# A change to a kernel

A Trainium2 kernel in Tile. Each change is traced through the code before it is run; then its result is given, and at the end why.

## The inputs

From the reference program:

~~~python
D_MODEL = 1024
BATCH = 1
SEQ = 256
DEPTH = 2
EPS = 1e-6
BLOCK = 128
MLA_HEADS = 8
MLA_Q_LORA = 256
MLA_KV_LORA = 128
MLA_NOPE = 64
MLA_ROPE = 32
MLA_V = 64
ROPE_BASE = 10000.0
DIL_HEADS = 8
DIL_HEAD_DIM = 64
DIL_PATTERNS = ((128, 1), (512, 4), (2048, 16))
SWA_Q_HEADS = 16
SWA_KV_HEADS = 2
SWA_HEAD_DIM = 64
SWA_WINDOW = 128
D_FF = -(-8 * D_MODEL // (3 * 256)) * 256
N_EVEN = (DEPTH + 1) // 2
N_ODD = DEPTH // 2
MIX_IN_A = MLA_Q_LORA + MLA_KV_LORA + MLA_ROPE
MIX_IN_B = 3 * DIL_HEADS * DIL_HEAD_DIM
MIX_IN = MIX_IN_A + MIX_IN_B
MIX_OUT = MLA_HEADS * MLA_V + DIL_HEADS * DIL_HEAD_DIM
MLA_QK = MLA_NOPE + MLA_ROPE
SWA_QKV = (SWA_Q_HEADS + 2 * SWA_KV_HEADS) * SWA_HEAD_DIM
SWA_OUT = SWA_Q_HEADS * SWA_HEAD_DIM
kernel_name = "hybrid_mla_dilated_swa_sink_trunk"
_drawn_inputs = setup_inputs
def setup_inputs(seed: int = 0) -> dict:
    key = jax.random.key(seed)
    ks = jax.random.split(key, 16)
    f32 = jnp.float32
    def w(k, shape, fan_in):
        return jax.random.normal(k, shape, f32) * (fan_in ** -0.5)
    def gain(k, shape):
        return 1.0 + 0.05 * jax.random.normal(k, shape, f32)
    return {
        "x": jax.random.normal(ks[0], (BATCH, SEQ, D_MODEL), f32),
        "attn_norm": gain(ks[1], (DEPTH, D_MODEL)),
        "ffn_norm": gain(ks[2], (DEPTH, D_MODEL)),
        "final_norm": gain(ks[3], (D_MODEL,)),
        "e_w_in": w(ks[4], (N_EVEN, D_MODEL, MIX_IN), D_MODEL),
        "e_q_norm": gain(ks[5], (N_EVEN, MLA_Q_LORA)),
        "e_kv_norm": gain(ks[6], (N_EVEN, MLA_KV_LORA)),
        "e_w_uq": w(ks[7], (N_EVEN, MLA_Q_LORA, MLA_HEADS * MLA_QK), MLA_Q_LORA),
        "e_w_ukv": w(ks[8], (N_EVEN, MLA_KV_LORA, MLA_HEADS * (MLA_NOPE + MLA_V)), MLA_KV_LORA),
        "e_w_out": w(ks[9], (N_EVEN, MIX_OUT, D_MODEL), MIX_OUT),
        "o_w_qkv": w(ks[10], (N_ODD, D_MODEL, SWA_QKV), D_MODEL),
        "o_sinks": jax.random.normal(ks[11], (N_ODD, SWA_Q_HEADS), f32),
        "o_w_out": w(ks[12], (N_ODD, SWA_OUT, D_MODEL), SWA_OUT),
        "f_w_gate_up": w(ks[13], (DEPTH, D_MODEL, 2 * D_FF), D_MODEL),
        "f_w_down": w(ks[14], (DEPTH, D_FF, D_MODEL), D_FF),
    }
def setup_inputs(seed=0):
    import zlib
    import numpy as np
    out = dict(_drawn_inputs(seed))
    spreads = {}
    factors = {'e_q_norm': 6.919, 'e_kv_norm': 4.24, 'ffn_norm': 2.78, 'o_sinks': 4.382}
    for name, (base, spread) in spreads.items():
        noise = np.random.default_rng([zlib.crc32(name.encode()), seed]).standard_normal(out[name].shape)
        drawn = base * np.exp(spread * noise) if base else spread * noise
        out[name] = __import__('jax').numpy.asarray(drawn.astype(out[name].dtype))
    for name, factor in factors.items():
        out[name] = (out[name] * factor).astype(out[name].dtype)
    return out
~~~

## The kernel

This version passes the check below.

~~~python
import math
from contextlib import ExitStack
import numpy as np
import concourse.bass as bass
import concourse.tile as tile
from concourse import mybir
from concourse._compat import with_exitstack
from concourse.masks import make_identity
F32 = mybir.dt.float32
F32R = mybir.dt.float32r
AF = mybir.ActivationFunctionType
ALU = mybir.AluOpType
P = 128
D = 1024
KT = D // P
S = 256
FF = 2816
NCH = FF // 256
EPS = 1e-6
WARM = 10
BIG = 3.0e38
MLA_SCALE = 1.0 / math.sqrt(96.0)
class Piece:
    def __init__(self, hi, lo, n):
        self.hi, self.lo, self.n = hi, lo, n
    def at(self, kt, a, b):
        return self.hi[:, kt * self.n + a : kt * self.n + b], self.lo[:, kt * self.n + a : kt * self.n + b]
@with_exitstack
def trunk(ctx: ExitStack, tc: tile.TileContext, dr):
    nc = tc.nc
    cpool = ctx.enter_context(tc.tile_pool(name="cpool", bufs=1))
    wpool = ctx.enter_context(tc.tile_pool(name="wpool", bufs=7))
    rpool = ctx.enter_context(tc.tile_pool(name="rpool", bufs=3))
    big = ctx.enter_context(tc.tile_pool(name="big", bufs=22))
    tpool = ctx.enter_context(tc.tile_pool(name="tpool", bufs=2))
    work = ctx.enter_context(tc.tile_pool(name="work", bufs=3))
    small = ctx.enter_context(tc.tile_pool(name="small", bufs=8))
    psum = ctx.enter_context(tc.tile_pool(name="psum", bufs=4, space=bass.MemoryType.PSUM))
    streams = {}
    def fetch(name, parts=1):
        src, n, kts = dr[name]
        u = streams.setdefault(name, [0, []])
        units, _, width = src.shape
        if u[0] >= units:
            return
        raw = rpool.tile([P, 2048], F32, tag="raw", name=f"raw_{name}_{u[0]}")
        per, cut = n * kts, width // parts
        for i in range(parts):
            nc.sync.dma_start(raw[:, i * cut : (i + 1) * cut], src[u[0]][:, i * cut : (i + 1) * cut])
        for i in range(width // per):
            hi = wpool.tile([P, 1024], F32R, tag="wh", name=f"wh_{name}_{u[0]}_{i}")
            lo = wpool.tile([P, 1024], F32R, tag="wl", name=f"wl_{name}_{u[0]}_{i}")
            step = min(per, cut)
            for a in range(0, per, step):
                part = raw[:, i * per + a : i * per + a + step]
                nc.scalar.copy(hi[:, a : a + step], part)
                nc.vector.tensor_sub(lo[:, a : a + step], part, hi[:, a : a + step].bitcast(F32))
            u[1].append(Piece(hi, lo, n))
        u[0] += 1
    def piece(name, i):
        while len(streams.get(name, [0, []])[1]) <= i:
            fetch(name)
        return streams[name][1][i]
    def mm3(out, act, w, first, last):
        (ah, al), (wh, wl) = act, w
        nc.tensor.matmul(out, ah, wh, start=first, stop=False)
        nc.tensor.matmul(out, ah, wl, start=False, stop=False)
        nc.tensor.matmul(out, al, wh, start=False, stop=last)
    def acc(name):
        return psum.tile([P, 512], F32, tag="acc", name=name)
    def att(tag, name):
        return psum.tile([P, 512], F32, tag=tag, bufs=1, name=name)
    turn = [0]
    def any_att(name):
        turn[0] += 1
        return att("tspo"[turn[0] % 4], name)
    def split(src, hi, lo):
        nc.scalar.copy(hi, src)
        nc.vector.tensor_sub(lo, src, hi.bitcast(F32))
    ident = cpool.tile([P, P], F32, tag="ident", name="ident")
    make_identity(nc, ident)
    mhalf = cpool.tile([P, 2], F32, tag="mhalf", name="mhalf")
    nc.gpsimd.memset(mhalf, -0.5)
    warm = cpool.tile([P, 512], mybir.dt.bfloat16, tag="warm", name="warm")
    nc.vector.memset(warm, 0.0)
    pw = acc("warm")
    for i in range(WARM):
        nc.tensor.matmul(pw, warm[:, :P], warm, start=i == 0, stop=i == WARM - 1)
    hT = [[[None] * KT for _ in range(2)] for _ in range(2)]
    def actT(b, kt):
        return hT[b][0][kt], hT[b][1][kt]
    g0 = cpool.tile([P, KT], F32, tag="g0", name="g0")
    nc.scalar.dma_start(g0, dr["g0T"])
    for q in range(4):
        fetch("c", 2 if q == 0 else 1)
        xq = big.tile([P, 512], F32, tag="big", name=f"xT{q}")
        nc.sync.dma_start(xq, dr["xT"][:, q * 512 : (q + 1) * 512])
        hi = tpool.tile([P, 512], F32R, tag="hTh", bufs=4, name=f"xTh{q}")
        lo = tpool.tile([P, 512], F32R, tag="hTl", bufs=4, name=f"xTl{q}")
        for j in range(2):
            kt = 2 * q + j
            sl = slice(j * S, (j + 1) * S)
            src = xq[:, sl]
            nc.scalar.activation(hi[:, sl], src, AF.Copy, scale=g0[:, kt : kt + 1])
            nc.vector.scalar_tensor_tensor(
                out=lo[:, sl], in0=src, scalar=g0[:, kt : kt + 1],
                in1=hi[:, sl].bitcast(F32), op0=ALU.mult, op1=ALU.subtract,
            )
            for b in range(2):
                hT[b][0][kt] = hi[:, j * S + b * P : j * S + (b + 1) * P]
                hT[b][1][kt] = lo[:, j * S + b * P : j * S + (b + 1) * P]
    pc = [acc(f"c{b}") for b in range(2)]
    for kt in range(KT):
        for b in range(2):
            mm3(pc[b][:, :416], actT(b, kt), piece("c", kt // 2).at(kt % 2, 0, 416), kt == 0, kt == KT - 1)
    fetch("b", 2)
    fetch("b", 2)
    h = [cpool.tile([P, D], F32, tag=f"h{b}", name=f"h{b}") for b in range(2)]
    for b in range(2):
        nc.sync.dma_start(h[b], dr["x"][b * P : (b + 1) * P, :])
    gqkv = cpool.tile([P, 384], F32, tag="gqkv", name="gqkv")
    nc.sync.dma_start(gqkv, dr["gqkv"])
    def rsqrt_eps(ms, name):
        w = ms.shape[1]
        r = small.tile([P, w], F32, tag="rstd", bufs=12, name=f"rstd_{name}")
        nc.vector.tensor_scalar_add(ms, ms, EPS)
        nc.gpsimd.tensor_tensor(out=r, in0=ms, in1=mhalf[:, :w], op=ALU.pow)
        return r
    def mean_squares(src, scale, dst, name):
        junk = work.tile([P, src.shape[1]], mybir.dt.bfloat16, tag="junk", bufs=1, name=f"junk_{name}")
        nc.scalar.activation(junk, src, AF.Square, scale=scale, accum_out=dst)
    def row_rstd(b, name):
        ms = small.tile([P, 1], F32, tag="ss", name=f"ss_{name}{b}")
        mean_squares(h[b], 1.0 / 32.0, ms, f"{name}{b}")
        return rsqrt_eps(ms, f"{name}{b}")
    rstd = [row_rstd(b, "n0") for b in range(2)]
    rope = cpool.tile([P, 2, 3, 64], F32, tag="rope", name="rope")
    mask = cpool.tile([P, S], F32, tag="mask", name="mask")
    fetch("uq")
    fetch("ukv")
    nc.sync.dma_start(rope, dr["rope"].rearrange("p (b t f) -> p b t f", b=2, t=3))
    nc.sync.dma_start(mask, dr["mask"])
    cT, kr = [], []
    for b in range(2):
        sc = small.tile([P, 2], F32, tag="sc", bufs=2, name=f"sc{b}")
        for j, n in enumerate((256, 128)):
            nc.vector.tensor_scalar_mul(sc[:, j : j + 1], rstd[b], 1.0 / math.sqrt(n))
        ms = small.tile([P, 2], F32, tag="ss2", name=f"ssc{b}")
        mean_squares(pc[b][:, 0:256], sc[:, 0:1], ms[:, 0:1], f"cq{b}")
        mean_squares(pc[b][:, 256:384], sc[:, 1:2], ms[:, 1:2], f"ckv{b}")
        r = rsqrt_eps(ms, f"c{b}")
        r2 = small.tile([P, 2], F32, tag="r2", bufs=2, name=f"r2{b}")
        nc.vector.tensor_scalar_mul(r2, r, rstd[b])
        cg = big.tile([P, 512], F32, tag="big", name=f"cg{b}")
        for j, (a, e) in enumerate(((0, 256), (256, 384))):
            nc.vector.scalar_tensor_tensor(
                out=cg[:, a:e], in0=pc[b][:, a:e], scalar=r2[:, j : j + 1], in1=gqkv[:, a:e],
                op0=ALU.mult, op1=ALU.mult,
            )
        c = small.tile([P, 32], F32, tag="krn", bufs=2, name=f"krn{b}")
        nc.scalar.activation(c, pc[b][:, 384:416], AF.Copy, scale=rstd[b])
        pt = any_att(f"cT{b}")
        for j in range(3):
            nc.tensor.transpose(pt[:, j * P : (j + 1) * P], cg[:, j * P : (j + 1) * P], ident)
        hi = big.tile([P, 512], F32R, tag="big", name=f"cTh{b}")
        lo = big.tile([P, 512], F32R, tag="big", name=f"cTl{b}")
        split(pt[:, :384], hi[:, :384], lo[:, :384])
        cT.append((hi, lo))
        krb = small.tile([P, 32], F32, tag="kr", bufs=2, name=f"kr{b}")
        t = [small.tile([P, 16], F32, tag="krt", bufs=4, name=f"krt{b}{i}") for i in range(2)]
        cos, nsin, sin = (rope[:, b, i, 0:16] for i in range(3))
        x1, x2 = c[:, 0:16], c[:, 16:32]
        nc.gpsimd.tensor_mul(krb[:, 0:16], x1, cos)
        nc.gpsimd.tensor_mul(krb[:, 16:32], x2, cos)
        nc.gpsimd.tensor_mul(t[0], x2, nsin)
        nc.gpsimd.tensor_mul(t[1], x1, sin)
        nc.gpsimd.tensor_add(krb[:, 0:16], krb[:, 0:16], t[0])
        nc.gpsimd.tensor_add(krb[:, 16:32], krb[:, 16:32], t[1])
        kr.append(krb)
    def ckt(b, kt):
        return cT[b][0][:, kt * P : (kt + 1) * P], cT[b][1][:, kt * P : (kt + 1) * P]
    def project(wname, base, per, groups, out, scale, name):
        jobs = []
        for j in groups:
            hold = {}
            def job(j, q, b, hold):
                if q == 0 and b == 0:
                    hold["p"] = [acc(f"{name}{j}{i}") for i in range(2)]
                for i in range(per):
                    kt = per * q + i
                    mm3(hold["p"][b], actT(b, kt), piece(wname, base(j) + q).at(i, 0, 512), kt == 0, kt == KT - 1)
                if q == KT // per - 1:
                    t = big.tile([P, 512], F32, tag="big", name=f"{name}s{j}{b}")
                    nc.scalar.activation(t, hold["p"][b], AF.Copy, scale=scale[b])
                    out[j][b] = t
            for q in range(KT // per):
                for b in range(2):
                    jobs.append(lambda j=j, q=q, b=b, hold=hold: job(j, q, b, hold))
        return jobs
    qkvB = [[None, None] for _ in range(3)]
    bjobs = project("b", lambda j: 4 * j, 2, range(3), qkvB, rstd, "b")
    for f in bjobs[:8]:
        f()
    qA = [[None, None], [None, None]]
    kA = [[None, None], [None, None]]
    vA = [None, None]
    for b in range(2):
        for half in range(2):
            pq = acc(f"pq{b}{half}")
            for kt in range(2):
                mm3(pq[:, :384], ckt(b, kt), piece("uq", kt).at(0, half * 384, (half + 1) * 384), kt == 0, kt == 1)
            t = big.tile([P, 512], F32, tag="big", name=f"qA{b}{half}")
            qA[b][half] = t[:, :384].rearrange("p (h f) -> p h f", f=96)
            nc.scalar.copy(t[:, :384], pq[:, :384])
            r = qA[b][half]
            x1, x2 = r[:, :, 64:80], r[:, :, 80:96]
            cos, nsin, sin = (rope[:, b, i, :].rearrange("p (h f) -> p h f", f=16) for i in range(3))
            tt = [work.tile([P, 4, 16], F32, tag="ropet", bufs=4, name=f"ropet{b}{half}{i}") for i in range(2)]
            nc.gpsimd.tensor_mul(tt[0], x2, nsin)
            nc.gpsimd.tensor_mul(tt[1], x1, sin)
            nc.gpsimd.tensor_mul(x1, x1, cos)
            nc.gpsimd.tensor_mul(x2, x2, cos)
            nc.gpsimd.tensor_add(x1, x1, tt[0])
            nc.gpsimd.tensor_add(x2, x2, tt[1])
        pk = acc(f"pk{b}")
        mm3(pk, ckt(b, 2), piece("ukv", 0).at(0, 0, 512), True, True)
        for half in range(2):
            t = big.tile([P, 512], F32, tag="big", name=f"kA{b}{half}")
            kA[b][half] = t[:, :384].rearrange("p (h f) -> p h f", f=96)
            nc.scalar.copy(
                kA[b][half][:, :, 0:64],
                pk[:, half * 256 : (half + 1) * 256].rearrange("p (h f) -> p h f", f=64),
            )
            nc.gpsimd.tensor_copy(kA[b][half][:, :, 64:96], kr[b].unsqueeze(1).to_broadcast([P, 4, 32]))
        pv = acc(f"pv{b}")
        mm3(pv, ckt(b, 2), piece("ukv", 0).at(0, 512, 1024), True, True)
        vA[b] = big.tile([P, 512], F32, tag="big", name=f"vA{b}")
        nc.scalar.copy(vA[b], pv)
    class Head:
        def __init__(self, name, rows, turnq, v, bias, scale, sink):
            self.name, self.rows, self.turnq, self.v = name, rows, turnq, v
            self.bias, self.scale, self.sink = bias, scale, sink
        def scores(self):
            qk, r, name = self.turnq["qk"], self.rows, self.name
            qT, kT = qk[r, 0:256], qk[r, 256:512]
            ps = att("s", f"s_{name}")
            nc.tensor.matmul(ps[:, 0:128], qT[:, 0:128], kT[:, 0:128], start=True, stop=True)
            nc.tensor.matmul(ps[:, 128:384], qT[:, 128:256], kT, start=True, stop=True)
            sn = work.tile([P, 386], F32, tag="sn", bufs=3, name=f"sn_{name}")
            e = work.tile([P, 386], F32, tag="e", bufs=4, name=f"e_{name}")
            nm = small.tile([P, 2], F32, tag="nm", name=f"nm_{name}")
            sm = small.tile([P, 2], F32, tag="sm", name=f"sm_{name}")
            rs = small.tile([P, 2], F32, tag="rs", name=f"rs_{name}")
            bias, sink = self.bias(), self.sink
            w = 0
            if sink is not None:
                nc.gpsimd.tensor_copy(sn[:, 128:130], sink.to_broadcast([P, 2]))
                w = 1
            for b, (pa, pe, a, ba) in enumerate(((0, 128, 0, 128), (128, 384, 130, 0))):
                nc.vector.tensor_tensor_reduce(
                    out=sn[:, a : a + pe - pa], in0=ps[:, pa:pe], in1=bias[:, ba:256], op0=ALU.add, op1=ALU.min,
                    scale=-self.scale, scalar=BIG if sink is None else sink, accum_out=nm[:, b : b + 1],
                )
                x, y = ((0, 128 + w), (130 - w, 386))[b]
                nc.scalar.activation(
                    e[:, x:y], sn[:, x:y], AF.Exp, bias=nm[:, b : b + 1], scale=-1.0, accum_out=sm[:, b : b + 1]
                )
            nc.vector.reciprocal(rs, sm)
            for b, (x, y) in enumerate(((0, 128), (130, 386))):
                nc.gpsimd.tensor_scalar(
                    out=e[:, x:y], in0=e[:, x:y], scalar1=rs[:, b : b + 1], scalar2=1.0, op0=ALU.mult, op1=ALU.mult
                )
            self.e = e
        def turn_p(self):
            pp = att("p", f"pT_{self.name}")
            for j, a in enumerate((0, 130, 258)):
                nc.tensor.transpose(pp[:, j * P : (j + 1) * P], self.e[:, a : a + P], ident)
            self.pT = work.tile([P, 384], F32, tag="pT", bufs=3, name=f"pTs_{self.name}")
            nc.scalar.copy(self.pT[:, 0:192], pp[:, 0:192])
            nc.vector.tensor_copy(self.pT[:, 192:384], pp[:, 192:384])
        def values(self, po, row):
            o, pT = po[row : row + 64, 0:256], self.pT
            nc.tensor.matmul(o, self.v(0), pT[:, 0:256], start=True, stop=False)
            nc.tensor.matmul(o[:, 128:256], self.v(1), pT[:, 256:384], start=False, stop=True)
    oT = [None] * 8
    def oact(b, kt):
        return oT[kt][:, b * P : (b + 1) * P], oT[kt][:, 256 + b * P : 256 + (b + 1) * P]
    def turn_qk(parts, d, store, name):
        pt = att("t", f"qkT_{name}")
        for j, t in enumerate(parts()):
            nc.tensor.transpose(pt[:d, j * P : (j + 1) * P], t, ident)
        qk = work.tile([P, 512], F32, tag="qk", bufs=3, name=f"qk_{name}")
        nc.vector.tensor_copy(qk[:d, 0:256], pt[:d, 0:256])
        nc.scalar.copy(qk[:d, 256:512], pt[:d, 256:512])
        store["qk"] = qk
    def attention(turns, heads, kt0, fill):
        n = len(heads)
        total = len(fill)
        def run(share):
            want = total - int(round(total * min(1.0, share)))
            while len(fill) > want:
                fill.pop(0)()
        def turn_of(i):
            if i < n and turns[i] is not None:
                turns[i]()
        po, step = None, 1.0 / (n + 2)
        def finish(i):
            nonlocal po
            if not 0 <= i < n:
                return
            if i % 2 == 0:
                po = att("o", f"o_{heads[i].name}")
            heads[i].values(po, 64 * (i % 2))
            if i % 2 == 1:
                o = big.tile([P, 512], F32R, tag="big", name=f"oT_{heads[i].name}")
                split(po[:, 0:256], o[:, 0:256], o[:, 256:512])
                oT[kt0 + i // 2] = o
        turn_of(0)
        turn_of(1)
        for i in range(-2, n + 1):
            t = (i + 2) * step
            if i + 2 < n:
                heads[i + 2].scores()
            run(t + step / 3)
            if 0 <= i < n:
                heads[i].turn_p()
            if i + 3 > 1:
                turn_of(i + 3)
            run(t + 2 * step / 3)
            finish(i - 1)
            run(t + step)
    turns, heads = [], []
    for i in range(8):
        st = {}
        half, k = i // 4, i % 4
        turns.append(lambda half=half, k=k, st=st, i=i: turn_qk(
            lambda: [t[half][:, k, :] for t in (qA[0], qA[1], kA[0], kA[1])], 96, st, f"a{i}"))
        heads.append(Head(
            f"a{i}", slice(0, 96), st, lambda b, i=i: vA[b][:, i * 64 : i * 64 + 64], lambda: mask, MLA_SCALE, None))
    attention(turns, heads, 0, bjobs[8:])
    biases = {}
    def bias_of(i):
        if i // 2 not in biases:
            t = work.tile([P, 2, 256], F32, tag="bias", bufs=3, name=f"bias{i // 2}")
            nc.sync.dma_start(t, dr["bias"][i // 2].rearrange("p (h f) -> p h f", f=256))
            biases[i // 2] = t
        return biases[i // 2][:, i % 2, :]
    def pairs(n, q, kd, v, bias0, sinks, name):
        turns, heads = [], []
        for i in range(n):
            if i % 2 == 0:
                st = {}
                turns.append(lambda i=i, st=st: turn_qk(
                    lambda: [q(i // 2, 0), q(i // 2, 1), kd(i // 2, 0), kd(i // 2, 1)], P, st, f"{name}{i}"))
            else:
                turns.append(None)
            r = slice(64 * (i % 2), 64 * (i % 2) + 64)
            heads.append(Head(
                f"{name}{i}", r, st, lambda b, i=i: v(i, b), lambda i=i: bias_of(bias0 + i), 0.125,
                None if sinks is None else sinks[:, i : i + 1]))
        return turns, heads
    class OutProj:
        def __init__(self, wname, name):
            self.w, self.name, self.po, self.done = wname, name, None, 0
        def one(self, kt, b):
            if self.po is None:
                self.po = [[acc(f"{self.name}{b}{n}") for n in range(2)] for b in range(2)]
            for n in range(2):
                self.mm(kt, b, n)
        def mm(self, kt, b, n):
            w = piece(self.w, kt).at(0, n * 512, n * 512 + 512)
            mm3(self.po[b][n], oact(b, kt), w, kt == 0, kt == 7)
        def jobs(self, kts):
            return [lambda kt=kt, b=b: self.one(kt, b) for kt in kts for b in range(2)]
        def finish(self, kts, g):
            for b in range(2):
                for n in range(2):
                    for kt in kts:
                        self.mm(kt, b, n)
                    new_h(b, self.po[b][n], n, g, self.name)
    out0 = OutProj("wo0", "p0")
    turns, heads = pairs(
        8, lambda p, b: qkvB[0][b][:, p * P : (p + 1) * P], lambda p, b: qkvB[1][b][:, p * P : (p + 1) * P],
        lambda i, b: vB_(i, b), 0, None, "b")
    def vB_(i, b):
        return qkvB[2][b][:, i * 64 : i * 64 + 64]
    attention(turns, heads, 4, out0.jobs(range(4)))
    def gain(i):
        t = tpool.tile([P, D], F32, tag="gain", name=f"gain{i}")
        nc.sync.dma_start(t, dr["gains"][i])
        return t
    def new_h(b, po, n, g, name):
        sl = slice(n * 512, (n + 1) * 512)
        nc.vector.tensor_add(h[b][:, sl], po, h[b][:, sl])
        hg = work.tile([P, 512], F32, tag="hg", bufs=3, name=f"hg_{name}{b}{n}")
        nc.vector.tensor_mul(hg, h[b][:, sl], g[:, sl])
        pt = any_att(f"hT_{name}{b}{n}")
        for j in range(4):
            nc.tensor.transpose(pt[:, j * P : (j + 1) * P], hg[:, j * P : (j + 1) * P], ident)
        hi = tpool.tile([P, 512], F32R, tag="hTh", bufs=4, name=f"hTh_{name}{b}{n}")
        lo = tpool.tile([P, 512], F32R, tag="hTl", bufs=4, name=f"hTl_{name}{b}{n}")
        split(pt, hi, lo)
        for j in range(4):
            hT[b][0][4 * n + j] = hi[:, j * P : (j + 1) * P]
            hT[b][1][4 * n + j] = lo[:, j * P : (j + 1) * P]
    def ffn(layer, finish, name):
        rs = [row_rstd(b, name) for b in range(2)]
        fT = []
        gu = f"gu{layer}"
        parts = {}
        def turn_f(ch):
            fs = parts[ch]
            pt = any_att(f"{name}fT{ch}")
            for b in range(2):
                for j in range(2):
                    nc.tensor.transpose(
                        pt[:, (2 * j + b) * P : (2 * j + b + 1) * P], fs[b][:, j * P : (j + 1) * P], ident
                    )
            hi = big.tile([P, 512], F32R, tag="big", name=f"{name}fTh{ch}")
            lo = big.tile([P, 512], F32R, tag="big", name=f"{name}fTl{ch}")
            split(pt, hi, lo)
            fT.append((hi, lo))
        for ch in range(NCH):
            pg = [acc(f"{name}g{ch}{b}") for b in range(2)]
            order = [(b, kt) for b in range(2) for kt in range(KT)] if ch == 0 else [
                (b, 2 * q + j) for q in range(4) for b in range(2) for j in range(2)
            ]
            for i, (b, kt) in enumerate(order):
                mm3(pg[b], actT(b, kt), piece(gu, 4 * ch + kt // 2).at(kt % 2, 0, 512), kt == 0, kt == KT - 1)
                if i == 7 and ch:
                    turn_f(ch - 1)
            fs = []
            for b in range(2):
                sl = work.tile([P, 256], F32, tag="silu", bufs=2, name=f"{name}s{ch}{b}")
                nc.scalar.activation(sl, pg[b][:, 0:256], AF.Silu, scale=rs[b])
                f = work.tile([P, 256], F32, tag="f", bufs=4, name=f"{name}f{ch}{b}")
                nc.vector.scalar_tensor_tensor(
                    out=f, in0=pg[b][:, 256:512], scalar=rs[b], in1=sl, op0=ALU.mult, op1=ALU.mult
                )
                fs.append(f)
            parts[ch] = fs
        def fact(b, kt):
            a = (2 * (kt % 2) + b) * P
            return tuple(t[:, a : a + P] for t in fT[kt // 2])
        pd = [[acc(f"{name}d{b}{n}") for n in range(2)] for b in range(2)]
        nk, last = 2 * NCH, 4
        dn = f"dn{layer}"
        for kt in range(nk - last):
            for b in range(2):
                for n in range(2):
                    mm3(pd[b][n], fact(b, kt), piece(dn, kt).at(0, n * 512, n * 512 + 512), kt == 0, False)
            if kt == 1:
                turn_f(NCH - 1)
        for b in range(2):
            for n in range(2):
                for kt in range(nk - last, nk):
                    mm3(pd[b][n], fact(b, kt), piece(dn, kt).at(0, n * 512, n * 512 + 512), False, kt == nk - 1)
                finish(b, n, pd[b][n])
    g = gain(0)
    out0.finish(range(4, 8), g)
    g1 = gain(1)
    ffn(0, lambda b, n, po: new_h(b, po, n, g1, "f0"), "f0")
    rstd1 = [row_rstd(b, "n1") for b in range(2)]
    nsink = cpool.tile([P, 16], F32, tag="nsink", name="nsink")
    sinks = cpool.tile([P, 16], F32, tag="sinks", name="sinks")
    nc.sync.dma_start(sinks, dr["sinks"])
    nc.vector.tensor_scalar_mul(nsink, sinks, -1.0)
    pkv = [acc(f"kv{b}") for b in range(2)]
    for b in range(2):
        for kt in range(KT):
            mm3(pkv[b][:, :256], actT(b, kt), piece("kv", kt // 4).at(kt % 4, 0, 256), kt == 0, kt == KT - 1)
    kd, vC = [], []
    for b in range(2):
        t = big.tile([P, 512], F32, tag="big", name=f"kvC{b}")
        for i in range(2):
            nc.scalar.activation(
                t[:, i * P : (i + 1) * P].rearrange("p (r f) -> p r f", f=64),
                pkv[b][:, i * 64 : i * 64 + 64].unsqueeze(1).to_broadcast([P, 2, 64]),
                AF.Copy, scale=rstd1[b],
            )
        nc.scalar.activation(t[:, 256:384], pkv[b][:, 128:256], AF.Copy, scale=rstd1[b])
        kd.append(t)
        vC.append(t)
    qC = [[None, None], [None, None]]
    for f in project("qc", lambda j: 4 * j, 2, [0], qC, rstd1, "qC"):
        f()
    out1 = OutProj("wo1", "p1")
    turns, heads = pairs(
        16, lambda p, b: qC[p // 4][b][:, (p % 4) * P : (p % 4 + 1) * P],
        lambda p, b: kd[b][:, (p // 4) * P : (p // 4 + 1) * P],
        lambda i, b: vC[b][:, 256 + 64 * (i // 8) : 256 + 64 * (i // 8) + 64], 8, nsink, "c")
    attention(turns[:8], heads[:8], 0, project("qc", lambda j: 4 * j, 2, [1], qC, rstd1, "qC"))
    attention(turns[8:], heads[8:], 4, out1.jobs(range(4)))
    g = gain(2)
    out1.finish(range(4, 8), g)
    gf = gain(3)
    ssf = [small.tile([P, 2], F32, tag="ssf", bufs=2, name=f"ssf{b}") for b in range(2)]
    def finish(b, n, po):
        sl = slice(n * 512, (n + 1) * 512)
        nc.vector.tensor_add(h[b][:, sl], po, h[b][:, sl])
        mean_squares(h[b][:, sl], 1.0 / 32.0, ssf[b][:, n : n + 1], f"fin{b}{n}")
        if n == 1:
            tot = small.tile([P, 1], F32, tag="ss", name=f"tot{b}")
            nc.vector.tensor_add(tot, ssf[b][:, 0:1], ssf[b][:, 1:2])
            r = rsqrt_eps(tot, f"fin{b}")
            for m in range(2):
                s2 = slice(m * 512, (m + 1) * 512)
                o = work.tile([P, 512], F32, tag="hg", bufs=3, name=f"out{b}{m}")
                nc.vector.scalar_tensor_tensor(
                    out=o, in0=h[b][:, s2], scalar=r, in1=gf[:, s2], op0=ALU.mult, op1=ALU.mult
                )
                nc.sync.dma_start(dr["out"][b * P : (b + 1) * P, s2], o)
    ffn(1, finish, "f1")
def _pack(w, n, kts, per_unit=2):
    k, cols = w.shape
    t = w.reshape(k // (P * kts), kts, P, cols // n, n).transpose(3, 0, 2, 1, 4)
    t = t.reshape(-1, P, kts * n)
    m = t.shape[0] // per_unit
    return np.ascontiguousarray(t.reshape(m, per_unit, P, kts * n).transpose(0, 2, 1, 3).reshape(m, P, -1))
def _tables():
    q = np.arange(P)[:, None]
    j = np.arange(S)[None, :]
    d = q + P - j
    neg = np.float64(-1.0e30)
    mask = np.where(d >= 0, 0.0, neg)
    m = (d <= 128) * 1.0 + ((d % 4 == 0) & (d <= 512)) * 1.0 + ((d % 16 == 0) & (d <= 2048)) * 1.0
    m = np.where(d >= 0, m, 0.0)
    lnm = np.where(m > 0, np.log(np.maximum(m, 1.0)), neg)
    heads = []
    for i in range(8):
        s = 2.0 ** -(i + 1)
        heads.append(np.where(m > 0, (lnm - s * d) * 8.0, neg))
    for i in range(16):
        s = 2.0 ** (-(i + 1) / 2.0)
        heads.append(np.where((d >= 0) & (d < 128), -s * d * 8.0, neg))
    bias = np.stack(heads).reshape(12, 2, P, S).transpose(0, 2, 1, 3).reshape(12, P, 2 * S)
    inv = np.float32(10000.0) ** (-np.arange(0, 32, 2, dtype=np.float32) / np.float32(32))
    ang = np.arange(S, dtype=np.float32)[:, None] * inv[None, :].astype(np.float32)
    cos, sin = np.cos(ang), np.sin(ang)
    rope = np.stack([np.tile(t, (1, 4)) for t in (cos, -sin, sin)], axis=1)
    rope = rope.reshape(2, P, 3, 64).transpose(1, 0, 2, 3).reshape(P, 384)
    f = lambda a: np.ascontiguousarray(a.astype(np.float32))
    return f(mask), f(bias), f(rope)
def kernel(**inputs):
    import concourse.bacc as _bacc
    from concourse.bass_utils import run_bass_kernel_spmd as _run
    a = {k: np.asarray(v) for k, v in inputs.items()}
    x = a["x"][0]
    rows = lambda t: np.ascontiguousarray(np.broadcast_to(t, (P,) + t.shape))
    win = a["e_w_in"][0]
    ukv = a["e_w_ukv"][0].reshape(P, 8, 2, 64).transpose(0, 2, 1, 3).reshape(P, 1024)
    wqkv = a["o_w_qkv"][0]
    mask, bias, rope = _tables()
    arrays = {
        "x": np.ascontiguousarray(x),
        "xT": np.ascontiguousarray(x.T.reshape(KT, P, S).transpose(1, 0, 2).reshape(P, KT * S)),
        "g0T": np.ascontiguousarray(a["attn_norm"][0].reshape(KT, P).T),
        "gqkv": rows(np.concatenate([a["e_q_norm"][0], a["e_kv_norm"][0]])),
        "gains": np.stack([rows(t) for t in (a["ffn_norm"][0], a["attn_norm"][1], a["ffn_norm"][1], a["final_norm"])]),
        "sinks": rows(a["o_sinks"][0]),
        "mask": mask,
        "bias": bias,
        "rope": rope,
    }
    weights = {
        "c": (win[:, :416], 416, 2, 1),
        "b": (win[:, 416:], 512, 2, 2),
        "uq": (a["e_w_uq"][0], 768, 1, 2),
        "ukv": (ukv, 1024, 1, 1),
        "wo0": (a["e_w_out"][0], 1024, 1, 2),
        "kv": (wqkv[:, 1024:], 256, 4, 2),
        "qc": (wqkv[:, :1024], 512, 2, 2),
        "wo1": (a["o_w_out"][0], 1024, 1, 2),
    }
    for l in range(2):
        gu = a["f_w_gate_up"][l].reshape(D, 2, NCH, 256).transpose(0, 2, 1, 3).reshape(D, 2 * FF)
        weights[f"gu{l}"] = (gu, 512, 2, 2)
        weights[f"dn{l}"] = (a["f_w_down"][l], 1024, 1, 2)
    for name, (w, n, kts, per) in weights.items():
        arrays["w_" + name] = _pack(w, n, kts, per)
    nc = _bacc.Bacc("TRN2", target_bir_lowering=False, num_devices=1)
    ins, dr = {}, {}
    for name, t in arrays.items():
        ins[f"in_{name}_dram"] = t
        ap = nc.dram_tensor(f"in_{name}_dram", t.shape, mybir.dt.from_np(t.dtype), kind="ExternalInput").ap()
        if name.startswith("w_"):
            dr[name[2:]] = (ap, weights[name[2:]][1], weights[name[2:]][2])
        else:
            dr[name] = ap
    dr["out"] = nc.dram_tensor("out_0_dram", (S, D), F32, kind="ExternalOutput").ap()
    with tile.TileContext(nc) as tc:
        trunk(tc, dr)
    r = _run(nc, [ins], core_ids=[0])
    return r.results[0]["out_0_dram"].reshape(1, S, D)
~~~

## The check

Each version is built for the chip and then run in the instruction-level simulator with its race detector on. The run must end, and the outputs must be finite and agree with the reference within bounds. A version can fail by a data race, a semaphore race, a deadlock, NaN or inf, wrong values, a read of memory that it has not written, or a refusal by the build. The simulator fills memory that was never written with NaN and refuses most reads of bytes that still belong to an earlier tile. Tile gives a tile its slot at its first write; tiles of one tag take their slots in the order in which the code first writes them, while other ready work may be reordered; a deadlock over slots is found when the kernel is built.

## Change 1, to the kernel above

~~~diff
--- before.py
+++ after.py
@@ -17,7 +17,7 @@
 FF = 2816
 NCH = FF // 256
 EPS = 1e-6
-WARM = 10
+WARM = 7
 BIG = 3.0e38
 MLA_SCALE = 1.0 / math.sqrt(96.0)
 class Piece:
@@ -37,30 +37,41 @@
     small = ctx.enter_context(tc.tile_pool(name="small", bufs=8))
     psum = ctx.enter_context(tc.tile_pool(name="psum", bufs=4, space=bass.MemoryType.PSUM))
     streams = {}
+    def load(name, parts=1):
+        src, n, kts = dr[name]
+        st = streams.setdefault(name, {"next": 0, "raw": [], "pieces": []})
+        u = st["next"]
+        st["next"] += 1
+        width = src.shape[2]
+        raw = rpool.tile([P, 2048], F32, tag="raw", name=f"raw_{name}_{u}")
+        cut = width // parts
+        for i in range(parts):
+            nc.sync.dma_start(raw[:, i * cut : (i + 1) * cut], src[u][:, i * cut : (i + 1) * cut])
+        st["raw"].append((raw, width, cut, u))
+    def part_weight(name):
+        _, n, kts = dr[name]
+        st = streams[name]
+        raw, width, cut, u = st["raw"].pop(0)
+        per = n * kts
+        for i in range(width // per):
+            hi = wpool.tile([P, 1024], F32R, tag="wh", name=f"wh_{name}_{u}_{i}")
+            lo = wpool.tile([P, 1024], F32R, tag="wl", name=f"wl_{name}_{u}_{i}")
+            step = min(per, cut, 512 if per == 1024 else 416)
+            for a in range(0, per, step):
+                e = min(per, a + step)
+                part = raw[:, i * per + a : i * per + e]
+                nc.scalar.copy(hi[:, a:e], part)
+                nc.vector.tensor_sub(lo[:, a:e], part, hi[:, a:e].bitcast(F32))
+            st["pieces"].append(Piece(hi, lo, n))
     def fetch(name, parts=1):
-        src, n, kts = dr[name]
-        u = streams.setdefault(name, [0, []])
-        units, _, width = src.shape
-        if u[0] >= units:
-            return
-        raw = rpool.tile([P, 2048], F32, tag="raw", name=f"raw_{name}_{u[0]}")
-        per, cut = n * kts, width // parts
-        for i in range(parts):
-            nc.sync.dma_start(raw[:, i * cut : (i + 1) * cut], src[u[0]][:, i * cut : (i + 1) * cut])
-        for i in range(width // per):
-            hi = wpool.tile([P, 1024], F32R, tag="wh", name=f"wh_{name}_{u[0]}_{i}")
-            lo = wpool.tile([P, 1024], F32R, tag="wl", name=f"wl_{name}_{u[0]}_{i}")
-            step = min(per, cut)
-            for a in range(0, per, step):
-                part = raw[:, i * per + a : i * per + a + step]
-                nc.scalar.copy(hi[:, a : a + step], part)
-                nc.vector.tensor_sub(lo[:, a : a + step], part, hi[:, a : a + step].bitcast(F32))
-            u[1].append(Piece(hi, lo, n))
-        u[0] += 1
+        load(name, parts)
+        part_weight(name)
     def piece(name, i):
-        while len(streams.get(name, [0, []])[1]) <= i:
-            fetch(name)
-        return streams[name][1][i]
+        while name not in streams or len(streams[name]["pieces"]) <= i:
+            if name not in streams or not streams[name]["raw"]:
+                load(name)
+            part_weight(name)
+        return streams[name]["pieces"][i]
     def mm3(out, act, w, first, last):
         (ah, al), (wh, wl) = act, w
         nc.tensor.matmul(out, ah, wh, start=first, stop=False)
@@ -92,9 +103,14 @@
     g0 = cpool.tile([P, KT], F32, tag="g0", name="g0")
     nc.scalar.dma_start(g0, dr["g0T"])
     for q in range(4):
-        fetch("c", 2 if q == 0 else 1)
         xq = big.tile([P, 512], F32, tag="big", name=f"xT{q}")
-        nc.sync.dma_start(xq, dr["xT"][:, q * 512 : (q + 1) * 512])
+        if q == 0:
+            nc.sync.dma_start(xq[:, 0:256], dr["xT"][:, 0:256])
+            fetch("c", 2)
+            nc.sync.dma_start(xq[:, 256:512], dr["xT"][:, 256:512])
+        else:
+            fetch("c")
+            nc.sync.dma_start(xq, dr["xT"][:, q * 512 : (q + 1) * 512])
         hi = tpool.tile([P, 512], F32R, tag="hTh", bufs=4, name=f"xTh{q}")
         lo = tpool.tile([P, 512], F32R, tag="hTl", bufs=4, name=f"xTl{q}")
         for j in range(2):
@@ -133,15 +149,17 @@
         ms = small.tile([P, 1], F32, tag="ss", name=f"ss_{name}{b}")
         mean_squares(h[b], 1.0 / 32.0, ms, f"{name}{b}")
         return rsqrt_eps(ms, f"{name}{b}")
-    rstd = [row_rstd(b, "n0") for b in range(2)]
+    rstd = []
     rope = cpool.tile([P, 2, 3, 64], F32, tag="rope", name="rope")
     mask = cpool.tile([P, S], F32, tag="mask", name="mask")
-    fetch("uq")
-    fetch("ukv")
+    load("b")
+    load("uq")
+    load("ukv")
     nc.sync.dma_start(rope, dr["rope"].rearrange("p (b t f) -> p b t f", b=2, t=3))
     nc.sync.dma_start(mask, dr["mask"])
     cT, kr = [], []
     for b in range(2):
+        rstd.append(row_rstd(b, "n0"))
         sc = small.tile([P, 2], F32, tag="sc", bufs=2, name=f"sc{b}")
         for j, n in enumerate((256, 128)):
             nc.vector.tensor_scalar_mul(sc[:, j : j + 1], rstd[b], 1.0 / math.sqrt(n))
@@ -199,7 +217,7 @@
         return jobs
     qkvB = [[None, None] for _ in range(3)]
     bjobs = project("b", lambda j: 4 * j, 2, range(3), qkvB, rstd, "b")
-    for f in bjobs[:8]:
+    for f in bjobs[:12]:
         f()
     qA = [[None, None], [None, None]]
     kA = [[None, None], [None, None]]
@@ -215,13 +233,14 @@
             r = qA[b][half]
             x1, x2 = r[:, :, 64:80], r[:, :, 80:96]
             cos, nsin, sin = (rope[:, b, i, :].rearrange("p (h f) -> p h f", f=16) for i in range(3))
+            eng = nc.gpsimd if half else nc.vector
             tt = [work.tile([P, 4, 16], F32, tag="ropet", bufs=4, name=f"ropet{b}{half}{i}") for i in range(2)]
-            nc.gpsimd.tensor_mul(tt[0], x2, nsin)
-            nc.gpsimd.tensor_mul(tt[1], x1, sin)
-            nc.gpsimd.tensor_mul(x1, x1, cos)
-            nc.gpsimd.tensor_mul(x2, x2, cos)
-            nc.gpsimd.tensor_add(x1, x1, tt[0])
-            nc.gpsimd.tensor_add(x2, x2, tt[1])
+            eng.tensor_mul(tt[0], x2, nsin)
+            eng.tensor_mul(tt[1], x1, sin)
+            eng.tensor_mul(x1, x1, cos)
+            eng.tensor_mul(x2, x2, cos)
+            eng.tensor_add(x1, x1, tt[0])
+            eng.tensor_add(x2, x2, tt[1])
         pk = acc(f"pk{b}")
         mm3(pk, ckt(b, 2), piece("ukv", 0).at(0, 0, 512), True, True)
         for half in range(2):
@@ -231,7 +250,7 @@
                 kA[b][half][:, :, 0:64],
                 pk[:, half * 256 : (half + 1) * 256].rearrange("p (h f) -> p h f", f=64),
             )
-            nc.gpsimd.tensor_copy(kA[b][half][:, :, 64:96], kr[b].unsqueeze(1).to_broadcast([P, 4, 32]))
+            nc.vector.tensor_copy(kA[b][half][:, :, 64:96], kr[b].unsqueeze(1).to_broadcast([P, 4, 32]))
         pv = acc(f"pv{b}")
         mm3(pv, ckt(b, 2), piece("ukv", 0).at(0, 512, 1024), True, True)
         vA[b] = big.tile([P, 512], F32, tag="big", name=f"vA{b}")
@@ -267,7 +286,7 @@
                 )
             nc.vector.reciprocal(rs, sm)
             for b, (x, y) in enumerate(((0, 128), (130, 386))):
-                nc.gpsimd.tensor_scalar(
+                nc.vector.tensor_scalar(
                     out=e[:, x:y], in0=e[:, x:y], scalar1=rs[:, b : b + 1], scalar2=1.0, op0=ALU.mult, op1=ALU.mult
                 )
             self.e = e
@@ -337,7 +356,7 @@
             lambda: [t[half][:, k, :] for t in (qA[0], qA[1], kA[0], kA[1])], 96, st, f"a{i}"))
         heads.append(Head(
             f"a{i}", slice(0, 96), st, lambda b, i=i: vA[b][:, i * 64 : i * 64 + 64], lambda: mask, MLA_SCALE, None))
-    attention(turns, heads, 0, bjobs[8:])
+    attention(turns, heads, 0, bjobs[12:])
     biases = {}
     def bias_of(i):
         if i // 2 not in biases:
@@ -495,21 +514,26 @@
     out1.finish(range(4, 8), g)
     gf = gain(3)
     ssf = [small.tile([P, 2], F32, tag="ssf", bufs=2, name=f"ssf{b}") for b in range(2)]
+    outs = [[], []]
     def finish(b, n, po):
         sl = slice(n * 512, (n + 1) * 512)
         nc.vector.tensor_add(h[b][:, sl], po, h[b][:, sl])
         mean_squares(h[b][:, sl], 1.0 / 32.0, ssf[b][:, n : n + 1], f"fin{b}{n}")
+        o = work.tile([P, 512], F32, tag="hg", bufs=3, name=f"out{b}{n}")
+        nc.vector.tensor_mul(o, h[b][:, sl], gf[:, sl])
+        outs[b].append(o)
         if n == 1:
             tot = small.tile([P, 1], F32, tag="ss", name=f"tot{b}")
-            nc.vector.tensor_add(tot, ssf[b][:, 0:1], ssf[b][:, 1:2])
-            r = rsqrt_eps(tot, f"fin{b}")
-            for m in range(2):
-                s2 = slice(m * 512, (m + 1) * 512)
-                o = work.tile([P, 512], F32, tag="hg", bufs=3, name=f"out{b}{m}")
-                nc.vector.scalar_tensor_tensor(
-                    out=o, in0=h[b][:, s2], scalar=r, in1=gf[:, s2], op0=ALU.mult, op1=ALU.mult
-                )
-                nc.sync.dma_start(dr["out"][b * P : (b + 1) * P, s2], o)
+            nc.vector.scalar_tensor_tensor(
+                out=tot, in0=ssf[b][:, 0:1], scalar=EPS, in1=ssf[b][:, 1:2], op0=ALU.add, op1=ALU.add
+            )
+            r = small.tile([P, 1], F32, tag="rstd", bufs=12, name=f"rstd_fin{b}")
+            nc.gpsimd.tensor_tensor(out=r, in0=tot, in1=mhalf[:, :1], op=ALU.pow)
+            o0, o1 = outs[b]
+            nc.vector.tensor_scalar_mul(o1, o1, r)
+            nc.scalar.activation(o0, o0, AF.Copy, scale=r)
+            nc.sync.dma_start(dr["out"][b * P : (b + 1) * P, 512:1024], o1)
+            nc.scalar.dma_start(dr["out"][b * P : (b + 1) * P, 0:512], o0)
     ffn(1, finish, "f1")
 def _pack(w, n, kts, per_unit=2):
     k, cols = w.shape
~~~

### Trace

**Step 1. Hunks in order.**
- `WARM` goes from 10 to 7: fewer warm matmuls into one "acc" bank.
- `fetch` is split into `load` (raw tile and DMA) and `part_weight` (wh/wl tiles and splits). The stream state becomes a dict, the end-of-units test is removed, and the split step is capped at 512 or 416.
- The first xT chunk arrives as two DMAs around `fetch("c", 2)`.
- `rstd` is filled inside the cT loop. `load("b")`, `load("uq")` and `load("ukv")` replace two fetches.
- `bjobs[:8]` becomes `[:12]`, and the fill becomes `bjobs[12:]`.
- RoPE for half 0, the kr copy and the softmax normalisation move to VectorE.
- The final `finish` uses two "hg" tiles per b, an inline rsqrt, and output DMAs on sync and scalar.

**Step 2. Warm.** With `WARM = 7`, i = 0 starts and i = 6 stops. `pw` is never read. Nothing else depends on the count.

**Step 3. Split ranges.** Is every byte of hi/lo written?
- "c": per = 832. Unit 0 has cut 416 and step 416, giving 0–416 and 416–832. Units 1–3 have cut 832 and step min(832, 832, 416) = 416, the same ranges.
- "uq": per = 768, width 1536, step 416, giving 0–416 and 416–768 by `e = min(per, a + step)`. Piece 1 reads raw from 768 to 1536.
- All 1024-wide pieces ("b", "ukv", wo, kv, qc, gu, dn) use step 512, giving 0–512 and 512–1024. "ukv" has width 1024 and one piece.

Each read through `at` lies within per. The uq read 384–768 crosses two written pieces, and both are in program order before the matmul.

**Step 4. Units out of range.** The guard is gone, so can `src[u]` exceed the units? For b, `load` runs explicitly once after two fetches, and otherwise on demand from `piece`. "b" has 1536 columns, so 3 × 4 = 12 pieces in 6 units, and the highest index is 4·2 + 3 = 11, unit 5. "c" has 4 units and 4 fetches. gu asks up to 4·10 + 3 = 43 of 44 pieces, dn up to 21 of 22. No load goes past the end.

**Step 5. Loaded but unsplit raw tiles.** rpool has 3 slots, and b2, uq0 and ukv0 now wait unsplit. Raw order is c0–c3, b0, b1, b2, uq0, ukv0.
- b2 needs c3's raw freed, uq0 needs b0's, ukv0 needs b1's; those splits stand earlier in the code.
- b1's second piece is b3, the eighth "wh" tile, and takes c0's slot after the kt 0–1 matmuls. Those need only c0 and xT.

All three raw slots are then full. The next raw request must not precede every split. Job 8 calls `piece("b", 4)`: the b raw list holds b2, so `if name not in streams or not streams[name]["raw"]` skips the load and `part_weight` drains it. `piece("uq", 0)` and `piece("ukv", 0)` do likewise. The next new raw, b3, comes in attention with `piece("b", 6)`, after all three are split. No cycle.

**Step 6. Weight slots.** wh order is c0–c3, b0–b3, b4, b5, uq0, uq1, ukv0, b6 and on. With seven slots, b4 and b5 follow c1 and c2; uq0 follows c3; uq1 and ukv0 follow b0 and b1. c pieces end with the pc loop, b0–b3 with jobs 0–7, b4/b5 with jobs 8–11, all before the uq matmuls in PE order. ukv0 is held over both b iterations while no other weight is requested.

**Step 7. Accumulators held open.** Jobs 8–11 are j = 1, q = 0, 1, so b10 and b11 now stay open through the uq/ukv section; they finish only in attention. "acc" has 4 slots. Order: warm, c0, c1, b00, b01, b10, b11, then pq00, pq01, pk0, pv0, pq10, pq11, pk1, pv1.
- When pq00 comes, b00 and b01 have been copied out by their activations (job 6 and 7, q = 3), so two banks remain to rotate. Each of pq, pk and pv is evacuated by a scalar copy immediately afterwards, with no dependence on b10.
- A strictly cyclic slot rule would put pk0 on b10's slot and close a cycle with attention. Tile's allocation, however, takes slots from a free pool, so pk0 can use whichever bank is released.
- In attention, j = 2 takes two more banks; nothing else there uses "acc".

Does the interleaving damage the sums? The Trainium skill's PSUM page says `first_mm` clears bits over only the 2 KiB bank it writes. Each acc tile is [128, 512] fp32, one full bank, so pq's start does not touch b10's bits. Banks total 4 + t, s, p, o = 8.

**Step 8. rstd order.** `rstd` is an empty list when declared; `rstd.append` in iteration b precedes `rstd[b]` for sc, r2 and krn. `project` receives the same list after both entries exist. The "rstd" tag has 12 slots: n0 and c four, f0, n1 and f1 six, fin two, twelve exactly, so nothing needs to recycle.

**Step 9. xT halves.** xq 0–256 is written before `fetch("c", 2)`, 256–512 after. j = 0 reads the first half, j = 1 the second. Both writes precede the reads in the code, and Tile orders each.

**Step 10. VectorE moves.** In half 0, `tt` reads the original x1 and x2 before `eng.tensor_mul(x1, x1, cos)`, in place with identical patterns. tt[0] = −x2·sin and tt[1] = x1·sin, so the sums are unchanged. All operands are F32 SBUF from partition 0: no differing quadrants, which the Trainium skill's VectorE page warns about. The kr copy reads a broadcast and writes columns 64:96, disjoint from the scalar copy's 0:64. The normalisation multiplies e in place by `rs[:, b : b + 1]`, the output of the preceding VectorE reciprocal. That page says a same-engine pointer scalar can be read stale without a semaphore; Tile tracks this read-after-write and emits the wait. The gap columns 128:130 are not read by `turn_p` (0, 130, 258).

**Step 11. Job counts.** `bjobs` has 3 × 4 × 2 = 24; 12 run, 12 remain. At i = 8 `run(t + step)` has share 11/10, so the list is drained before the b attention reads qkvB.

**Step 12. Final finish.** Order is (0,0), (0,1), (1,0), (1,1). "hg" has 3 slots for out00, out01, out10, out11. out11 needs out00's or out01's release, which follows its output DMA, already issued at (0,1). tot = (ss0 + EPS) + ss1, then pow −0.5: the same value as before. `o0` is scaled on ScalarE with a [P,1] scale, `o1` on VectorE; columns 0:512 come from o0 and 512:1024 from o1, matching n = 0 and 1. `outs[b]` has two entries at n == 1. The stores are disjoint, and all 256 rows are written.

**Step 13. Weighing.** No operand is illegal, no tag grows, and no byte is read before its write. The riskiest new access is the pair b10/b11 held through the pq/pk/pv section; it closes by the immediate copies such as `nc.scalar.copy(t[:, :384], pq[:, :384])` together with free-pool allocation. The three unsplit raws close by the `"raw"` test in `piece`. The forecast is a pass, with a slot deadlock at step 7 as the remaining risk.

Verdict before the run: it passes the check (chance of passing: 84 in 100).

### Result

The version passed the check.

## Why change 1 passed

A near version read memory that it had not written, or went out of bounds:

~~~text
RuntimeError: Attempt to read data for sbuf tensor raw_c_1_117 (id: 17) accessed memory that's partially uninitialized
~~~

From that version to this one:

~~~diff
--- before.py
+++ after.py
@@ -57,9 +57,10 @@
             hi = wpool.tile([P, 1024], F32R, tag="wh", name=f"wh_{name}_{u}_{i}")
             lo = wpool.tile([P, 1024], F32R, tag="wl", name=f"wl_{name}_{u}_{i}")
-            step = min(per, cut, 512 if per > 768 else per)
+            step = min(per, cut, 512 if per == 1024 else 416)
             for a in range(0, per, step):
-                part = raw[:, i * per + a : i * per + a + step]
-                nc.scalar.copy(hi[:, a : a + step], part)
-                nc.vector.tensor_sub(lo[:, a : a + step], part, hi[:, a : a + step].bitcast(F32))
+                e = min(per, a + step)
+                part = raw[:, i * per + a : i * per + e]
+                nc.scalar.copy(hi[:, a:e], part)
+                nc.vector.tensor_sub(lo[:, a:e], part, hi[:, a:e].bitcast(F32))
             st["pieces"].append(Piece(hi, lo, n))
     def fetch(name, parts=1):
~~~

The break could most easily come in `part_weight`, where a fixed step walks a weight piece that it need not divide. Each "c" unit is 832 columns wide (n = 416, kts = 2, one piece per unit), and its DMA fills raw columns 0–832 of a 2048-column tile.

In the near version the step was `min(per, cut, 512 if per > 768 else per)`. Unit 0 is fetched as `fetch("c", 2)`, so cut is 416 and the step is 416, which divides 832. Unit 1 comes from `fetch("c")`, with cut 832 and step 512. Its second trip then read raw columns 512–1024, of which 832–1024 were never written. The message names `raw_c_1`, the first such unit, and says "partially uninitialized".

Here two things hold. `512 if per == 1024 else 416` gives "c" the step 416, so 0–416 and 416–832. `e = min(per, a + step)` stops the last trip at the piece's end. The clamp is now needed for "uq": per is 768, so the second trip ends at 768 instead of 832. Unclamped, uq's second piece would run to raw column 1600, past the 1536 written. The 1024-wide pieces split evenly at 512.

The rule, every byte that such a copy or subtraction reads must have been written, comes from the check and the message.

The trace in hindsight. The forecast was right. Step 3 decided it: its ranges for "c" and "uq" recount correctly and it quotes the clamp. One phrase is loose. Step 12 says tot is "the same value as before", but the old order was (ss0 + ss1) + EPS and the new one is (ss0 + EPS) + ss1, equal only up to fp32 rounding.

Step 7 relied on slots coming from a free pool and not in strict rotation, and step 13 kept a slot deadlock there as the remaining risk. Under strict rotation pk0, fourth after b10 in the four-slot order, would have waited on b10, which finishes later in attention. The pass shows the build found no such cycle, in line with the free pool that step 7 relied on. The chip itself was not run.

To carry over. When a loop over a buffer gets a fixed step, divide every width and part count it serves by that step, the first unit and a later one separately, and check that the last trip is clamped to the bytes the DMA wrote.
